# A change to a kernel

A Trainium2 kernel in raw Bass. Each change is traced through the code before it is run; then its result is given, and at the end why.

## The inputs

From the reference program:

~~~python
D_MODEL = 1024
BATCH = 1
SEQ = 1024
DEPTH = 2
EPS = 1e-6
D_ATT = D_MODEL // 2
D_HY = D_MODEL - D_ATT
ATT_HEADS = 4
ATT_V_DIM = D_ATT // ATT_HEADS
ATT_QK_DIM = ATT_V_DIM // 2
ROPE_DIM = ATT_QK_DIM // 4
ROPE_THETA = 500000.0
Q_BLOCK = 128
HY_SHORT_CONV = 3
HY_EMB_BANDS = 16
HY_EMB_DIM = 1 + 2 * HY_EMB_BANDS
HY_FILTER_FF = 64
HY_TARGET = 1e-2
HY_FAST_DECAY = 0.3
HY_SLOW_DECAY = 1.5
HY_MIN_DECAY = math.log(HY_TARGET) / HY_SLOW_DECAY
HY_MAX_DECAY = math.log(HY_TARGET) / HY_FAST_DECAY
IN_EVEN = 3 * D_ATT + 3 * D_HY
ML_HEADS = 4
ML_V_DIM = D_MODEL // ML_HEADS
ML_QK_DIM = ML_V_DIM // 2
ML_CHUNK = 128
SHORT_CONV = 3
ML_QK_W = 2 * ML_HEADS * ML_QK_DIM
IN_ODD = ML_QK_W + 2 * D_MODEL + 4 * ML_HEADS
N_GROUPS = 4
EXPERTS_PER_GROUP = 8
N_EXPERTS = N_GROUPS * EXPERTS_PER_GROUP
TOP_K = 2
D_EXPERT = D_MODEL // 2
MOE_BLOCK = 128
N_EVEN = (DEPTH + 1) // 2
N_ODD = DEPTH // 2
kernel_name = 'hybrid_diffattn_hyena_mlstm_hmoe_encoder'
~~~

The reference program's inputs, by name, type and shape:

~~~text
x: float32 [1, 1024, 1024]
mix_norm: float32 [2, 1024]
ffn_norm: float32 [2, 1024]
ev_w_in: float32 [1, 1024, 3072]
ev_q_norm: float32 [1, 64]
ev_k_norm: float32 [1, 64]
ev_lam_q1: float32 [1, 64]
ev_lam_k1: float32 [1, 64]
ev_lam_q2: float32 [1, 64]
ev_lam_k2: float32 [1, 64]
ev_subln: float32 [1, 128]
ev_hy_conv_w: float32 [1, 3, 1536]
ev_hy_conv_b: float32 [1, 1536]
ev_hy_f_w1: float32 [1, 33, 64]
ev_hy_f_b1: float32 [1, 64]
ev_hy_f_freq: float32 [1, 64]
ev_hy_f_w2: float32 [1, 64, 64]
ev_hy_f_b2: float32 [1, 64]
ev_hy_f_w3: float32 [1, 64, 1024]
ev_hy_skip: float32 [1, 512]
ev_w_out: float32 [1, 1024, 1024]
od_w_in: float32 [1, 1024, 3088]
od_conv_w: float32 [1, 3, 1024]
od_conv_b: float32 [1, 1024]
od_gate_b: float32 [1, 16]
od_out_norm: float32 [1, 1024]
od_w_out: float32 [1, 1024, 1024]
moe_wg: float32 [2, 1024, 4]
moe_bg: float32 [2, 4]
moe_we: float32 [2, 1024, 32]
moe_be: float32 [2, 32]
moe_w1: float32 [2, 32, 1024, 512]
moe_w3: float32 [2, 32, 1024, 512]
moe_w2: float32 [2, 32, 512, 1024]
~~~

## The kernel

This version passes the check below. Parts that the changes do not touch are left out, as marked.

~~~python
from contextlib import ExitStack
import numpy as np
import concourse.bass as bass
from concourse import mybir
F32 = mybir.dt.float32
F32R = mybir.dt.float32r
I32 = mybir.dt.int32
ALU = mybir.AluOpType
ACT = mybir.ActivationFunctionType
AX = mybir.AxisListType.X
P = 128
D = 1024
T = 1024
NT = T // P
KD = D // P
HALF = 512
EPS = 1e-6
AH = 4
DK = 64
DV = 128
ROPE = 16
NC = 2 * AH
HC = 512 // P
FF = 64
EMB = 33
NF = 4
MH = 4
MV = 256
MVA = MV + 1
GROWS = 36
NEG = -1e30
KSCALE = 128 ** -0.5
NG = 4
EG = 8
NE = NG * EG
# ... lines 36 to 52 left out
def build(nc, I, out):
    ctx = ExitStack()
    with ctx:
# ... lines 56 to 68 left out
        def take(n):
            assert n <= POOL, n
            return pool[:n]
# ... lines 72 to 79 left out
        def sb(stack, name, shape, dt=F32, side=None):
            return stack.enter_context(nc.sbuf_tensor(name, shape, dt, side=side))
# ... lines 82 to 89 left out
        ident = sb(ctx, "ident", [P, P])
# ... lines 91 to 96 left out
        psum = ctx.enter_context(nc.psum_tensor("psum", [P, 8, 512], F32))
# ... lines 98 to 139 left out
        def rest_of(out, whole, high):
            return nc.vector.tensor_tensor(out, whole, high.bitcast(F32), ALU.subtract)
        def split_product(dst, lhs, rhs, start, stop):
            nc.tensor.matmul(dst, lhs[0], rhs[0], start=start, stop=False)
            nc.tensor.matmul(dst, lhs[0], rhs[1], start=False, stop=False)
            return nc.tensor.matmul(dst, lhs[1], rhs[0], start=False, stop=stop)
        @phase
        def first_norm(src, gain):
            (gain_in, squared, mean_ok, root_ok, recip_ok, xn_ok, tr_lo, tr_hi, copied_lo, copied_hi) = take(10)
            x_in = pool[10:10 + NT // 2]
            with ExitStack() as st:
# ... lines 151 to 158 left out
                with nc.Block() as block:
# ... lines 160 to 189 left out
                        def move(j):
                            dve.wait_ge(tr_hi, j + 1)
                            nc.vector.tensor_copy(xnT[:, 4:8, j * P:(j + 1) * P],
                                                  psum[:, 2 * (j % 4) + 1, :].rearrange("p (k t) -> p k t", k=4)
                                                  ).then_inc(copied_hi, 1)
# ... lines 195 to 208 left out
                    def _(pe):
                        pe.wait_ge(consts_in, 16)
                        for j in range(NT):
# ... lines 212 to 220 left out
                                    last.then_inc(tr_lo, 1)
# ... lines 222 to 230 stand in the diff
                qn = sb(st, "qn", [P, 3, 512])
# ... lines 232 to 238 left out
                STEPS = 2 * NT
                def tile(j):
                    return xnT[:, :, j * P:(j + 1) * P]
                with nc.Block() as block:
# ... lines 243 to 250 left out
                    def _(pe):
                        def turn(i):
# ... lines 253 to 258 stand in the diff
                            last.then_inc(turned, 1)
                        for i in range(3 * NT):
                            c, j = divmod(i, NT)
                            pe.wait_ge(x_rest, i + 1)
# ... lines 263 to 277 left out
                    def _(act):
                        def split_w(c):
                            chunk_wait(act, S_ATT + c)
                            for half in range(2):
                                ks = slice(4 * half, 4 * half + 4)
                                nc.scalar.copy(wH[:, c % 2, ks, :], wide(S_ATT + c)[:, ks, :]).then_inc(w_high, 1)
                        def split_x(i):
                            if i < 3 * NT:
                                if i >= 2:
                                    act.wait_ge(proj, i - 1)
                                nc.scalar.copy(xH[:, i % 2, :, :], tile(i % NT)).then_inc(x_high, 1)
# ... lines 289 to 295 stand in the diff
                        split_w(0)
                        split_x(1)
                        split_w(1)
                        for i in range(STEPS):
# ... lines 300 to 305 left out
                            nc.scalar.activation(stat[:, 1, i % 2, :], stat[:, 0, i % 2, :], ACT.Sqrt,
                                                 scale=(64.0 if i < NT else 1.0)).then_inc(root_ok, 1)
# ... lines 308 to 319 left out
                    def _(dve):
                        did = Tally(chain)
                        def split_w(c):
                            for half in range(2):
                                ks = slice(4 * half, 4 * half + 4)
                                dve.wait_ge(w_high, 2 * c + half + 1)
                                rest_of(wide_rest(S_ATT + c)[:, ks, :], wide(S_ATT + c)[:, ks, :], wH[:, c % 2, ks, :]
                                        ).then_inc(w_rest, 1)
                        def split_x(i):
# ... lines 329 to 334 stand in the diff
                            dve.wait_ge(root_ok, i + 1)
                            n = did(nc.vector.reciprocal(stat[:, 2, i % 2, :], stat[:, 1, i % 2, :]))
# ... lines 337 to 365 left out
                        for i in range(STEPS):
# ... lines 367 to 369 left out
                            ).then_inc(summed, 1)
                            dve.wait_ge(summed, i + 1)
                            nc.vector.tensor_scalar(stat[:, 0, i % 2, :], stat[:, 2, i % 2, :], 1.0 / DK, EPS,
                                                    ALU.mult, ALU.add).then_inc(mean_ok, 1)
# ... lines 374 to 401 stand in the diff
                    return psum[:, b:b + 2, :].rearrange("p a b -> p (a b)")
                with nc.Block() as block:
                    @block.sync
                    def _(sp):
                        for n, name in enumerate(("ev_lam_q1", "ev_lam_q2", "ev_lam_k1", "ev_lam_k2")):
# ... lines 407 to 424 stand in the diff
                                if i:
                                    pe.wait_ge(wt_hi, i)
                            else:
# ... lines 428 to 470 stand in the diff
                            if u >= 4:
                                dve.wait_ge(expd, u - 3)
                            nc.vector.tensor_reduce(nmx[:, i % 2, c:c + 1], pair(u), AX, ALU.max, negate=True
                                                    ).then_inc(max_neg, 1)
# ... lines 475 to 538 stand in the diff
            (gain_in, gate_in0, gate_in1, squared, gated, mean_ok, root_ok, scaled, turned, copied,
             chain) = take(11)
            gate_in = (gate_in0, gate_in1)
            W = heads * width
            banks = W // 512
            with ExitStack() as st:
                sq = sb(st, f"sq_{name}", [P, 2, W])
                ss = sb(st, f"ss_{name}", [P, NT, heads])
                ms, sd, rs = (sb(st, f"{n}_{name}", [P, NT, heads]) for n in ("ms", "sd", "rs"))
                g_bc = sb(st, f"g_{name}", [P, W])
# ... lines 549 to 589 left out
                        def mean(j):
                            dve.wait_ge(squared, j + 1)
                            nc.vector.tensor_scalar(ms[:, j, :], ss[:, j, :], 1.0 / width, EPS, ALU.mult, ALU.add
                                                    ).then_inc(mean_ok, 1)
# ... lines 594 to 632 left out
        def out_phase(name, yT, yL, s0, xsrc, xdst, gain):
# ... lines 634 to 636 left out
            with ExitStack() as st:
# ... lines 638 to 642 left out
                ss, ms, sd, rs = (sb(st, f"{n}_out{name}", [P, NT]) for n in ("ss", "ms", "sd", "rs"))
# ... lines 644 to 648 left out
                with nc.Block() as block:
# ... lines 650 to 683 left out
                        def move(j):
                            act.wait_ge(tr_lo, j + 1)
                            nc.scalar.copy(xnT[:, 0:4, j * P:(j + 1) * P],
                                           psum[:, TURN, :].rearrange("p (k t) -> p k t", k=4)).then_inc(copied_lo, 1)
# ... lines 688 to 730 left out
                    def _(dve):
# ... lines 732 to 746 left out
                        def move(j):
                            dve.wait_ge(tr_hi, j + 1)
                            nc.vector.tensor_copy(xnT[:, 4:8, j * P:(j + 1) * P],
                                                  psum[:, TURN + 1, :].rearrange("p (k t) -> p k t", k=4)
                                                  ).then_inc(copied_hi, 1)
                        for i in range(STEPS):
# ... lines 753 to 768 left out
                            nc.vector.scalar_tensor_tensor(out=xn[:, j % 2, :], in0=x_all[:, j, :], scalar=rs[:, one],
                                                           in1=g_bc[:], op0=ALU.mult, op1=ALU.mult).then_inc(xn_ok, 1)
                            if j >= 2:
                                move(j - 2)
                        move(NT - 2)
# ... lines 774 to 788 stand in the diff
                def x_piece(n):
                    half, quad = divmod(n, 2)
                    return (slice(None), slice(4 * quad, 4 * quad + 4), slice(half * 512, (half + 1) * 512))
# ... lines 792 to 817 stand in the diff
                                    chunk_wait(act, S_HY + i // HC)
                                if i >= 2:
                                    act.wait_ge(proj, i - 1)
                                nc.scalar.copy(wH[:, i % 2, :, :], block_of(wide, i)).then_inc(w_high, 1)
                        split_w(0)
# ... lines 823 to 839 stand in the diff
                                rest_of(block_of(wide_rest, i), block_of(wide, i), wH[:, i % 2, :, :]
                                        ).then_inc(w_rest, 1)
                        split_w(0)
                        for n in range(4):
                            dve.wait_ge(x_high, n + 1)
                            rest_of(xnL[x_piece(n)], xnT[x_piece(n)], xnH[x_piece(n)]).then_inc(x_rest, 1)
                        split_w(1)
                        nc.vector.memset(up[:, :, 0:1], 0.0).then_inc(edges, 1)
# ... lines 848 to 855 stand in the diff
                            dve.wait_ge(padded, i + 1)
# ... lines 857 to 859 left out
                            m = did(nc.vector.scalar_tensor_tensor(out=a, in0=u[:, 1:T + 1], scalar=cw[:, n, 1:2],
# ... lines 861 to 872 stand in the diff
            (tab_in, lin, argued, waved, filt, decayed, mixed, normed, turned, moved, skipped, chain,
# ... lines 874 to 897 left out
                    def _(sp):
                        for t, src in ((zp[:], I["c_positions"]), (w1[:], I["hy_w1"]), (w2[:], I["hy_w2"]),
                                       (w3[:], I["hy_w3"]), (fb[:], I["hy_fb"]), (tneg[:], I["c_tneg"]),
                                       (delta[:], I["c_delta"].partition_broadcast(P)), (skip[:], I["hy_skip"])):
                            sp.dma_start(t, src).then_inc(tab_in, 16)
# ... lines 903 to 952 left out
                    def _(pool_e):
                        pool_e.wait_ge(patched, 2)
                        nc.gpsimd.memset(ab[0:1, 0, 1, :], 0.0).then_inc(mixed, 1)
# ... lines 956 to 1027 left out
        def even_tables(zT):
            both = zT[:].rearrange("p n c -> p (n c)").rearrange("p (s k m) -> p s k m", s=2, k=NF)
# ... lines 1030 to 1091 stand in the diff
                        terms = [
                            [(0, 0, 1), (1, 1, 1), (2, 2, -1), (3, 3, -1)],
                            [(0, 1, 1), (1, 0, 1), (2, 3, -1), (3, 2, -1)],
                            [(0, 2, 1), (1, 3, 1), (2, 0, 1), (3, 1, 1)],
# ... lines 1096 to 1114 stand in the diff
                                    zero = (2, 3) if s < 2 else (0, 1)
                                    for o in zero:
# ... lines 1117 to 1145 left out
                    def _(sp):
                        for s in (1, 3):
                            sp.dma_start(itab[:, s, :, :], I["c_idft"][s]).then_inc(tab_in, 16)
# ... lines 1149 to 1224 left out
                    def _(sp):
                        for dst, src in ((wr, I["r_w"][layer]), (br, I["r_b"][layer].partition_broadcast(P)),
                                         (cst, I["c_router"].partition_broadcast(P)), (tok, I["c_tok"])):
                            sp.dma_start(dst[:], src).then_inc(tab_in, 16)
# ... lines 1229 to 1768 left out
                ss, ms, sd, rs = (sb(st, f"{n}_re", [P, NT]) for n in ("ss", "ms", "sd", "rs"))
# ... lines 1770 to 1772 left out
                    def _(sp):
                        for j in range(NT):
                            sp.dma_start(x_all[:, j, :], rows[:, j, :]).then_inc(x_in[j], 16)
                            if j == 0:
                                sp.dma_start(g_bc[:], gain.partition_broadcast(P)).then_inc(gain_in, 16)
# ... lines 1778 to 1872 left out
                    def _(sp):
                        sp.dma_start(cw[:], I["ml_conv_w"]).then_inc(weights_in, 16)
                        sp.dma_start(cb[:], I["ml_conv_b"]).then_inc(weights_in, 16)
                        sp.dma_start(gw[:], I["ml_gate_w"]).then_inc(weights_in, 16)
                        refill(sp, S_ML, S_ML + 2, proj, 4)
# ... lines 1878 to 1968 left out
        def ml_project_vo(vA, xnH):
            (proj, evac, staged0, staged1, edges, w_high, w_rest) = take(7)
            staged = (staged0, staged1)
            with ExitStack() as st:
# ... lines 1973 to 1975 left out
                HEADS = 2 * MH
# ... lines 1977 to 1981 left out
                    def _(sp):
                        refill(sp, C0, S_OUT1, proj, 2 * NT)
# ... lines 1984 to 2028 left out
                    def _(dve):
                        nc.vector.memset(vA[:, :, :, MV:MVA], 1.0).then_inc(edges, 1)
                        for n in range(HEADS):
                            dve.wait_ge(w_high, n + 1)
                            rest_of(columns(wide_rest, n), columns(wide, n), wH[:, n % 2, :, :]).then_inc(w_rest, 1)
# ... lines 2034 to 2050 left out
                    def _(sp):
                        sp.dma_start(gb[:], I["ml_gate_b"]).then_inc(bias_in, 16)
# ... lines 2053 to 2309 left out
                end_phase()
# ... lines 2311 to 2328 stand in the diff
                hyena_filter(z, zT, hs, hd, hinv)
                Z = sb(hy, "Z", [P, 4, NF, 512])
# ... lines 2331 to 2335 left out
        hs = xnT[:].rearrange("p k t -> p (k t)").rearrange("p (j c) -> p j c", j=NT)
        with ExitStack() as ml:
            qkT = sb(ml, "ml_qkT", [P, 8, T])
            G = sb(ml, "ml_G", [P, NT, 4 * GROWS])
            with ExitStack() as proj:
                xnH = sb(proj, "xn_high1", [P, KD, T], F32R, side="right")
# ... lines 2342 to 2358 left out
                def _(sp):
                    for n in range(RING):
                        sp.wait_ge(chunk_in[n], 16 * issued[n])
def constants():
# ... lines 2363 to 2389 left out
    for par in range(2):
# ... lines 2391 to 2397 left out
    c["c_dft"] = np.ascontiguousarray(
        fwd.reshape(4, NF, P, NF, P).transpose(3, 2, 0, 1, 4)).astype(f)
# ... lines 2400 to 2407 stand in the diff
def layouts(a):
    r = {
# ... lines 2410 to 2416 left out
        "ev_subln": np.tile(a["ev_subln"], (AH, 1)).reshape(AH * DV),
# ... lines 2418 to 2435 left out
    for n, (src, at) in enumerate(((0, 0), (8, 32), (4, 0), (12, 32))):
# ... lines 2437 to 2456 left out
~~~

## The check

Each version is built for the chip and then run in the instruction-level simulator with its race detector on. The run must end, and the outputs must be finite and agree with the reference within bounds. A version can fail by a data race, a semaphore race, a deadlock, NaN or inf, wrong values, a read of memory that it has not written, or a refusal by the build. The simulator fills memory that was never written with NaN and refuses most reads of bytes that still belong to an earlier tile.

## Change 1, to the kernel above

~~~diff
--- before.py
+++ after.py
@@ -222,9 +222,9 @@
                             last.then_inc(tr_hi, 1)
                 end_phase()
         @phase
-        def attention_project(qkT, v):
+        def attention_project(q, kH, kL, v):
             (proj, qk_read, squared, summed, mean_ok, root_ok, normed, turned, qk_moved, v_copied, tab_in,
-             chain, x_high, x_rest, w_high, w_rest) = take(16)
+             chain, x_high, x_rest, w_high, w_rest, k_rest) = take(17)
             with ExitStack() as st:
                 sq = sb(st, "sq_qk", [P, 2, 512])
                 stat = sb(st, "stat_qk", [P, 3, 2, NC])
@@ -253,6 +253,8 @@
                             pe.wait_ge(normed, i + 1)
                             if i >= 2:
                                 pe.wait_ge(qk_moved, i - 1)
+                            if i >= NT + 2:
+                                pe.wait_ge(k_rest, i - NT - 1)
                             for h in range(AH):
                                 last = nc.tensor.transpose(psum[:, 4 + i % 2, h * P:(h + 1) * P],
                                                            qn[:, i % 3, h * P:(h + 1) * P], ident[:])
@@ -289,7 +291,7 @@
                         def move(i):
                             act.wait_ge(turned, i + 1)
                             c, j = divmod(i, NT)
-                            nc.scalar.copy(qkT[:, c, :, j * P:(j + 1) * P],
+                            nc.scalar.copy((kH if c else q)[:, :, j * P:(j + 1) * P],
                                            psum[:, 4 + i % 2, :].rearrange("p (h t) -> p h t", h=AH)
                                            ).then_inc(qk_moved, 1)
                         split_x(0)
@@ -329,6 +331,11 @@
                             if i < 3 * NT:
                                 dve.wait_ge(x_high, i + 1)
                                 rest_of(xL[:, i % 2, :, :], tile(i % NT), xH[:, i % 2, :, :]).then_inc(x_rest, 1)
+                        def move_rest(j):
+                            js = slice(j * P, (j + 1) * P)
+                            dve.wait_ge(qk_moved, NT + j + 1)
+                            rest_of(kL[:, :, js], psum[:, 4 + j % 2, :].rearrange("p (h t) -> p h t", h=AH),
+                                    kH[:, :, js]).then_inc(k_rest, 1)
                         def normalise(i):
                             c, j = divmod(i, NT)
                             q = qn[:, i % 3, :].rearrange("p (n d) -> p n d", d=DK)
@@ -374,28 +381,33 @@
                             split_x(i + 2)
                             if i:
                                 normalise(i - 1)
+                            if i >= NT + 3:
+                                move_rest(i - 3 - NT)
                             if i == NT:
                                 split_w(2)
                         normalise(STEPS - 1)
                         for j in range(NT):
                             split_x(STEPS + j + 2)
+                            if j < 3:
+                                move_rest(NT - 3 + j)
                 end_phase()
         @phase
-        def attention(qkT, v, o):
+        def attention(q, kH, kL, v, o):
             (scored, max_neg, expd, comb, turned_lo, turned_hi, wt_lo, wt_hi, summed, o_copied, lam_in, lam_ok,
-             chain) = take(13)
+             chain, q_high, q_rest) = take(15)
             with ExitStack() as st:
                 pr = sb(st, "probs", [P, 2, 2, T])
-                w = sb(st, "attn_w", [P, 2, T])
+                qH = sb(st, "q_high", [P, 2, P], F32R)
+                qL = sb(st, "q_rest", [P, 2, P], F32R)
                 wT = sb(st, "attn_wT", [P, 2, NT, P])
                 nmx = sb(st, "neg_max", [P, 2, 2])
                 l = sb(st, "row_sum", [P, 2, 2])
-                r = sb(st, "row_recip", [P, 2, 2])
+                r = sb(st, "row_recip", [P, AH * NT, 2])
+                ratio = sb(st, "row_ratio", [P, 2])
                 lam = sb(st, "lam", [P, 4, DK])
                 lp = sb(st, "lam_prod", [P, 2, DK])
                 ls = sb(st, "lam_sum", [P, 4])
                 STEPS = AH * NT
-                LAG = 2
                 TB, OB = 6, 7
                 def pair(u):
                     b = 2 * (u % 3)
@@ -407,18 +419,22 @@
                             sp.dma_start(lam[:, n, :], I[name].partition_broadcast(P)).then_inc(lam_in, 16)
                     @block.tensor
                     def _(pe):
-                        def scores(u):
-                            i, c = divmod(u, 2)
+                        def scores(i, half):
                             h, j = divmod(i, NT)
-                            if u >= 3:
-                                pe.wait_ge(expd, u - 2)
-                            rows = slice(c * DK, (c + 1) * DK)
-                            for half in range(2):
-                                last = nc.tensor.matmul(psum[:, 2 * (u % 3) + half, :],
-                                                        qkT[rows, 0, h, j * P:(j + 1) * P],
-                                                        qkT[rows, 1, h, half * 512:(half + 1) * 512],
-                                                        start=True, stop=True)
-                            last.then_inc(scored, 1)
+                            if half == 0:
+                                pe.wait_ge(q_rest, i + 1)
+                                if i >= 1:
+                                    pe.wait_ge(expd, 2 * i - 1)
+                            products = ((qH, kH), (qL, kH), (qH, kL))
+                            keys = slice(half * 512, (half + 1) * 512)
+                            for n, (qs, ks) in enumerate(products):
+                                for c in range(2):
+                                    rows = slice(c * DK, (c + 1) * DK)
+                                    u = 2 * i + c
+                                    last = nc.tensor.matmul(psum[:, 2 * (u % 3) + half, :], qs[rows, i % 2, :],
+                                                            ks[rows, h, keys], start=(n == 0), stop=(n == 2))
+                                    if half == 1 and n == 2:
+                                        last.then_inc(scored, 1)
                         def turn(i, half):
                             if half == 0:
                                 pe.wait_ge(comb, i + 1)
@@ -428,43 +444,54 @@
                                 pe.wait_ge(wt_lo, i + 1)
                             for k in range(4):
                                 last = nc.tensor.transpose(psum[:, TB, k * P:(k + 1) * P],
-                                                           w[:, i % 2, (4 * half + k) * P:(4 * half + k + 1) * P],
+                                                           pr[:, i % 2, 1, (4 * half + k) * P:(4 * half + k + 1) * P],
                                                            ident[:])
                             last.then_inc(turned_hi if half else turned_lo, 1)
-                        def values(i):
+                        def values(i, half):
                             h, j = divmod(i, NT)
-                            pe.wait_ge(wt_hi, i + 1)
-                            if i:
-                                pe.wait_ge(o_copied, i)
-                            for k in range(NT):
+                            if half == 0:
+                                pe.wait_ge(wt_hi, i + 1)
+                                if i >= 2:
+                                    pe.wait_ge(o_copied, i - 1)
+                            for k in range(4 * half, 4 * half + 4):
                                 last = nc.tensor.matmul(psum[:, OB, (i % 2) * DV:(i % 2 + 1) * DV], wT[:, i % 2, k, :],
                                                         v[:, k, h * DV:(h + 1) * DV], start=(k == 0), stop=(k == NT - 1))
-                            last.then_inc(summed, 1)
-                        for i in range(STEPS + LAG):
-                            late = i - LAG
-                            if late >= 0:
-                                turn(late, 0)
+                            if half:
+                                last.then_inc(summed, 1)
+                        for i in range(STEPS + 3):
                             if i < STEPS:
-                                scores(2 * i)
-                            if late >= 0:
-                                turn(late, 1)
-                            if i < STEPS:
-                                scores(2 * i + 1)
-                            if late >= 0:
-                                values(late)
+                                scores(i, 0)
+                                scores(i, 1)
+                            for half in range(2):
+                                if 0 <= i - 2 < STEPS:
+                                    turn(i - 2, half)
+                                if i >= 3:
+                                    values(i - 3, half)
+                    @block.gpsimd
+                    def _(pool_e):
+                        for i in range(STEPS):
+                            h, j = divmod(i, NT)
+                            b, piece = i % 2, q[:, h, j * P:(j + 1) * P]
+                            if i >= 2:
+                                pool_e.wait_ge(scored, 2 * i - 2)
+                            nc.gpsimd.tensor_copy(qH[:, b, :], piece).then_inc(q_high, 1)
+                            pool_e.wait_ge(q_high, i + 1)
+                            nc.gpsimd.tensor_tensor(qL[:, b, :], piece, qH[:, b, :].bitcast(F32), ALU.subtract
+                                                    ).then_inc(q_rest, 1)
                     @block.vector
                     def _(dve):
                         did = Tally(chain)
-                        dve.wait_ge(lam_in, 64)
-                        n = did(nc.vector.tensor_tensor(lp[:], lam[:, 0:2, :], lam[:, 2:4, :], ALU.mult))
-                        dve.wait_ge(chain, n)
-                        nc.vector.tensor_reduce(ls[:, 0:2], lp[:], AX, ALU.add).then_inc(lam_ok, 1)
-                        dve.wait_ge(lam_ok, 2)
-                        n = did(nc.vector.tensor_tensor(ls[:, 0:1], ls[:, 3:4], ls[:, 2:3], ALU.subtract))
-                        dve.wait_ge(chain, n)
-                        lam_init = 0.8 - 0.6
-                        n = did(nc.vector.tensor_scalar(ls[:, 1:2], ls[:, 0:1], -lam_init, None, ALU.add))
-                        dve.wait_ge(chain, n)
+                        def difference():
+                            dve.wait_ge(lam_in, 64)
+                            n = did(nc.vector.tensor_tensor(lp[:], lam[:, 0:2, :], lam[:, 2:4, :], ALU.mult))
+                            dve.wait_ge(chain, n)
+                            nc.vector.tensor_reduce(ls[:, 0:2], lp[:], AX, ALU.add).then_inc(lam_ok, 1)
+                            dve.wait_ge(lam_ok, 2)
+                            n = did(nc.vector.tensor_tensor(ls[:, 0:1], ls[:, 3:4], ls[:, 2:3], ALU.subtract))
+                            dve.wait_ge(chain, n)
+                            lam_init = 0.8 - 0.6
+                            n = did(nc.vector.tensor_scalar(ls[:, 1:2], ls[:, 0:1], -lam_init, None, ALU.add))
+                            dve.wait_ge(chain, n)
                         def row_max(u):
                             i, c = divmod(u, 2)
                             dve.wait_ge(scored, u + 1)
@@ -475,64 +502,58 @@
                         def combine(i):
                             b = i % 2
                             dve.wait_ge(expd, 2 * i + 2)
-                            n = did(nc.vector.reciprocal(r[:, b, :], l[:, b, :]))
+                            n = did(nc.vector.reciprocal(r[:, i, :], l[:, b, :]))
                             dve.wait_ge(chain, n)
-                            n = did(nc.vector.tensor_tensor(r[:, b, 1:2], r[:, b, 1:2], ls[:, 1:2], ALU.mult))
+                            n = did(nc.vector.scalar_tensor_tensor(out=ratio[:, b:b + 1], in0=l[:, b, 0:1],
+                                                                   scalar=ls[:, 1:2], in1=r[:, i, 1:2],
+                                                                   op0=ALU.mult, op1=ALU.mult))
                             dve.wait_ge(chain, n)
-                            n = did(nc.vector.tensor_scalar(pr[:, b, 1, :], pr[:, b, 1, :], r[:, b, 1:2], None, ALU.mult))
-                            dve.wait_ge(chain, n)
-                            if i >= 2:
-                                dve.wait_ge(turned_hi, i - 1)
-                            nc.vector.scalar_tensor_tensor(out=w[:, b, :], in0=pr[:, b, 0, :], scalar=r[:, b, 0:1],
-                                                           in1=pr[:, b, 1, :], op0=ALU.mult, op1=ALU.add
+                            nc.vector.scalar_tensor_tensor(out=pr[:, b, 1, :], in0=pr[:, b, 1, :], scalar=ratio[:, b:b + 1],
+                                                           in1=pr[:, b, 0, :], op0=ALU.mult, op1=ALU.add
                                                            ).then_inc(comb, 1)
-                        def move(i):
-                            dve.wait_ge(turned_hi, i + 1)
-                            if i >= 2:
-                                dve.wait_ge(summed, i - 1)
-                            nc.vector.tensor_copy(wT[:, i % 2, 4:8, :].rearrange("p k t -> p (k t)"), psum[:, TB, :]
-                                                  ).then_inc(wt_hi, 1)
-                        for i in range(STEPS + LAG):
+                        for i in range(STEPS + 1):
                             if i < STEPS:
                                 row_max(2 * i)
-                            if i >= LAG:
-                                move(i - LAG)
-                            if 1 <= i <= STEPS:
+                                row_max(2 * i + 1)
+                            if i == 1:
+                                difference()
+                            if i >= 1:
                                 combine(i - 1)
-                            if i < STEPS:
-                                row_max(2 * i + 1)
                     @block.scalar
                     def _(act):
-                        act.wait_ge(lam_ok, 1)
-                        nc.scalar.activation(ls[:, 2:4], ls[:, 0:2], ACT.Exp).then_inc(lam_ok, 1)
                         def expo(u):
                             i, c = divmod(u, 2)
                             act.wait_ge(max_neg, u + 1)
                             if i >= 2:
-                                act.wait_ge(comb, i - 1)
+                                act.wait_ge(turned_hi if c else comb, i - 1)
                             nc.scalar.activation(pr[:, i % 2, c, :], pair(u), ACT.Exp, bias=nmx[:, i % 2, c:c + 1],
                                                  accum_out=l[:, i % 2, c:c + 1]).then_inc(expd, 1)
-                        def move(i):
-                            act.wait_ge(turned_lo, i + 1)
+                        def move(i, half):
+                            act.wait_ge(turned_hi if half else turned_lo, i + 1)
                             if i >= 2:
                                 act.wait_ge(summed, i - 1)
-                            nc.scalar.copy(wT[:, i % 2, 0:4, :].rearrange("p k t -> p (k t)"), psum[:, TB, :]
-                                           ).then_inc(wt_lo, 1)
+                            nc.scalar.copy(wT[:, i % 2, 4 * half:4 * half + 4, :].rearrange("p k t -> p (k t)"),
+                                           psum[:, TB, :]).then_inc(wt_hi if half else wt_lo, 1)
                         def keep(i):
                             h, j = divmod(i, NT)
                             act.wait_ge(summed, i + 1)
-                            nc.scalar.copy(o[:, j, h * DV:(h + 1) * DV], psum[:, OB, (i % 2) * DV:(i % 2 + 1) * DV]
-                                           ).then_inc(o_copied, 1)
-                        for i in range(STEPS + LAG):
-                            if i >= LAG:
-                                move(i - LAG)
+                            nc.scalar.activation(o[:, j, h * DV:(h + 1) * DV], psum[:, OB, (i % 2) * DV:(i % 2 + 1) * DV],
+                                                 ACT.Copy, scale=r[:, i, 0:1]).then_inc(o_copied, 1)
+                        for i in range(STEPS + 3):
+                            late = i - 2
+                            if 0 <= late < STEPS:
+                                move(late, 0)
                             if i < STEPS:
                                 expo(2 * i)
-                            if i >= LAG + 1:
-                                keep(i - LAG - 1)
+                            if 0 <= late < STEPS:
+                                move(late, 1)
                             if i < STEPS:
                                 expo(2 * i + 1)
-                        keep(STEPS - 1)
+                            if i == 0:
+                                act.wait_ge(lam_ok, 1)
+                                nc.scalar.activation(ls[:, 2:4], ls[:, 0:2], ACT.Exp).then_inc(lam_ok, 1)
+                            if i >= 3:
+                                keep(i - 3)
                 end_phase()
         @phase
         def head_norm(name, o, heads, width, gain, post, gate, yT):
@@ -774,15 +795,22 @@
                         move(NT - 1)
                 end_phase()
         @phase
-        def hyena_project(z, yT, xnH):
-            (proj, padded, convolved, weights_in, edges, chain, x_high, x_rest, w_high, w_rest) = take(10)
+        def hyena_project(z, yT, xnH, o, gain, post):
+            (proj, padded, convolved, weights_in, edges, chain, x_high, x_rest, w_high, w_rest,
+             gain_in, squared, mean_ok, root_ok, scaled, turned, copied) = take(17)
             with ExitStack() as st:
+                sq = sb(st, "sq_att", [P, 2, AH * DV])
+                ss, ms, sd, rs = (sb(st, f"{n}_att", [P, NT, AH]) for n in ("ss", "ms", "sd", "rs"))
+                g_bc = sb(st, "g_att", [P, AH * DV])
                 up = sb(st, "u_padded", [P, 2, T + 2])
                 acc = sb(st, "conv_acc", [P, 2, T])
                 cw = sb(st, "hy_conv_w", [P, 3 * HC, 3])
                 cb = sb(st, "hy_conv_b", [P, 3 * HC])
                 wH = sb(st, "w_high_hy", [P, 2, KD, P], F32R)
                 STEPS = 3 * HC
+                TURN = 6
+                def head(h):
+                    return slice(h * DV, (h + 1) * DV)
                 def block_of(w, i):
                     c, ct = divmod(i, HC)
                     return w(S_HY + c)[:, :, ct * P:(ct + 1) * P]
@@ -792,26 +820,52 @@
                 with nc.Block() as block:
                     @block.sync
                     def _(sp):
+                        sp.dma_start(g_bc[:], gain.partition_broadcast(P)).then_inc(gain_in, 16)
                         sp.dma_start(cw[:], I["hy_conv_w"]).then_inc(weights_in, 16)
                         sp.dma_start(cb[:], I["hy_conv_b"]).then_inc(weights_in, 16)
                         refill(sp, S_HY, S_OUT0, proj, HC)
                     @block.tensor
                     def _(pe):
+                        def turn(j):
+                            pe.wait_ge(scaled, j + 1)
+                            if j >= 2:
+                                pe.wait_ge(copied, j - 1)
+                            for k in range(AH):
+                                last = nc.tensor.transpose(psum[:, TURN + j % 2, k * P:(k + 1) * P],
+                                                           o[:, j, k * P:(k + 1) * P], ident[:])
+                            last.then_inc(turned, 1)
                         for i in range(STEPS):
                             pe.wait_ge(w_rest, i + 1)
-                            if i >= 4:
-                                pe.wait_ge(padded, i - 3)
+                            if i >= 3:
+                                pe.wait_ge(padded, i - 2)
                             for half in range(2):
                                 ts = slice(half * 512, (half + 1) * 512)
                                 for k in range(KD):
                                     if i == 0 and k % 4 == 0:
                                         pe.wait_ge(x_rest, 2 * half + k // 4 + 1)
-                                    last = split_product(psum[:, 2 * (i % 4) + half, :],
+                                    last = split_product(psum[:, 2 * (i % 3) + half, :],
                                                          (wH[:, i % 2, k, :], block_of(wide_rest, i)[:, k, :]),
                                                          (xnH[:, k, ts], xnL[:, k, ts]), k == 0, k == KD - 1)
                             last.then_inc(proj, 1)
+                            if i < NT:
+                                turn(i)
                     @block.scalar
                     def _(act):
+                        def squares(j):
+                            if j >= 2:
+                                act.wait_ge(squared, j - 1)
+                            for h in range(AH):
+                                ins = nc.scalar.activation(sq[:, j % 2, head(h)], o[:, j, head(h)], ACT.Square,
+                                                           accum_out=ss[:, j, h:h + 1])
+                            ins.then_inc(squared, 1)
+                        def root(j):
+                            act.wait_ge(mean_ok, j + 1)
+                            nc.scalar.activation(sd[:, j, :], ms[:, j, :], ACT.Sqrt).then_inc(root_ok, 1)
+                        def move(j):
+                            act.wait_ge(turned, j + 1)
+                            nc.scalar.copy(yT[:, 0:4, j * P:(j + 1) * P],
+                                           psum[:, TURN + j % 2, :].rearrange("p (k t) -> p k t", k=4)
+                                           ).then_inc(copied, 1)
                         def split_w(i):
                             if i < STEPS:
                                 if i % HC == 0:
@@ -823,17 +877,38 @@
                         for n in range(4):
                             nc.scalar.copy(xnH[x_piece(n)], xnT[x_piece(n)]).then_inc(x_high, 1)
                         split_w(1)
+                        squares(0)
+                        squares(1)
+                        root(0)
                         for i in range(STEPS):
                             act.wait_ge(proj, i + 1)
                             if i >= 2:
                                 act.wait_ge(convolved, i - 1)
                             nc.scalar.copy(up[:, i % 2, 1:T + 1],
-                                           psum[:, 2 * (i % 4):2 * (i % 4) + 2, :].rearrange("p a b -> p (a b)")
+                                           psum[:, 2 * (i % 3):2 * (i % 3) + 2, :].rearrange("p a b -> p (a b)")
                                            ).then_inc(padded, 1)
                             split_w(i + 2)
+                            if i + 2 < NT:
+                                squares(i + 2)
+                            if i + 1 < NT:
+                                root(i + 1)
+                            if i < NT:
+                                move(i)
                     @block.vector
                     def _(dve):
                         did = Tally(chain)
+                        def mean(j):
+                            dve.wait_ge(squared, j + 1)
+                            nc.vector.tensor_scalar(ms[:, j, :], ss[:, j, :], 1.0 / DV, EPS, ALU.mult, ALU.add
+                                                    ).then_inc(mean_ok, 1)
+                        def scale(j):
+                            dve.wait_ge(root_ok, j + 1)
+                            dve.wait_ge(chain, did(nc.vector.reciprocal(rs[:, j, :], sd[:, j, :])))
+                            for h in range(AH):
+                                ins = nc.vector.scalar_tensor_tensor(out=o[:, j, head(h)], in0=o[:, j, head(h)],
+                                                                     scalar=rs[:, j, h:h + 1], in1=g_bc[:, head(h)],
+                                                                     op0=ALU.mult, op1=ALU.mult)
+                            ins.then_inc(scaled, 1)
                         def split_w(i):
                             if i < STEPS:
                                 dve.wait_ge(w_high, i + 1)
@@ -848,8 +923,14 @@
                         nc.vector.memset(up[:, :, T + 1:T + 2], 0.0).then_inc(edges, 1)
                         dve.wait_ge(edges, 2)
                         dve.wait_ge(weights_in, 32)
+                        dve.wait_ge(gain_in, 16)
+                        dve.wait_ge(chain, did(nc.vector.tensor_scalar(g_bc[:], g_bc[:], post, None, ALU.mult)))
+                        mean(0)
+                        scale(0)
                         for i in range(STEPS):
                             split_w(i + 2)
+                            if i + 1 < NT:
+                                mean(i + 1)
                             c, ct = divmod(i, HC)
                             n = (2 - c) * HC + ct
                             a, u = acc[:, i % 2, :], up[:, i % 2, :]
@@ -861,12 +942,15 @@
                                                                    in1=a, op0=ALU.mult, op1=ALU.add))
                             dve.wait_ge(chain, m)
                             dst = (z[:, ct, :], a, yT[:, 4 + ct, :])[c]
+                            if c == 2:
+                                dve.wait_ge(turned, NT)
                             nc.vector.scalar_tensor_tensor(out=dst, in0=u[:, 2:T + 2], scalar=cw[:, n, 2:3],
                                                            in1=a, op0=ALU.mult, op1=ALU.add).then_inc(convolved, 1)
                             if c == 1:
                                 dve.wait_ge(convolved, i + 1)
-                                nc.vector.tensor_tensor(z[:, ct, :], z[:, ct, :], a, ALU.mult).then_inc(chain, 1)
-                                did.n += 1
+                                did(nc.vector.tensor_tensor(z[:, ct, :], z[:, ct, :], a, ALU.mult))
+                            if i + 1 < NT:
+                                scale(i + 1)
                 end_phase()
         @phase
         def hyena_filter(z, zT, hs, hd, hinv):
@@ -1030,62 +1114,62 @@
             return both[:, 0, :, :], both[:, 1, :, :]
         @phase
         def hyena_forward(zT, hs, hd, Z):
-            (copied, row_moved, mixed, used, chain, early) = take(6)
-            BUFS = 4
+            (done, copied, mixed, chain, early) = take(5)
+            BUFS = 2
             piece_ins = pool[8:8 + BUFS]
             with ExitStack() as st:
                 tab = sb(st, "dft_tables", [P, BUFS, NF, P])
+                K = sb(st, "filter_freq", [P, 4, 512])
                 acc = sb(st, "freq_acc", [P, 4, 512])
                 tmp = sb(st, "freq_tmp", [P, 4, 512])
-                mid = sb(st, "filter_at_512", [1, 512])
                 PIECES = NF * 4
+                mid = Z[0:1, 0, NF - 1, :]
+                def order_of(n, what):
+                    return 2 * n + what + (n >= 3)
+                MID = 6
+                RESULTS = 2 * PIECES + 1
                 with nc.Block() as block:
                     @block.sync
                     def _(sp):
-                        for n in range(2 * PIECES):
+                        for n in range(PIECES):
                             if n >= BUFS:
-                                sp.wait_ge(used, n - BUFS + 1)
-                            kt, t = divmod(n % PIECES, 4)
+                                sp.wait_ge(done, order_of(n - BUFS, 1) + 1 + (n - BUFS == 2))
+                            kt, t = divmod(n, 4)
                             sp.dma_start(tab[:, n % BUFS, :, :], I["c_dft"][kt, :, t, :, :]
                                          ).then_inc(piece_ins[n % BUFS], 16)
+                        sp.wait_ge(done, RESULTS)
                         for n, tables in enumerate(even_tables(zT)):
                             sp.dma_start(tables, I["c_idft"][2 * n]).then_inc(early, 16)
                         sp.wait_ge(early, 32)
                     @block.tensor
                     def _(pe):
-                        def transform(n, dst, src, cols=slice(None)):
+                        def transform(n, r, src, rows=slice(None)):
                             par = n % 2
+                            if r >= 8:
+                                pe.wait_ge(copied, r - 7)
                             for m in range(NF):
-                                last = nc.tensor.matmul(dst, tab[:, n % BUFS, m, cols], src[:, par * NF + m, :],
-                                                        start=(m == 0), stop=(m == NF - 1))
-                            return last
+                                last = nc.tensor.matmul(psum[rows, r % 8, :], tab[:, n % BUFS, m, rows],
+                                                        src[:, par * NF + m, :], start=(m == 0), stop=(m == NF - 1))
+                            last.then_inc(done, 1)
                         for n in range(PIECES):
                             pe.wait_ge(piece_ins[n % BUFS], 16 * (n // BUFS + 1))
-                            if n >= 8:
-                                pe.wait_ge(copied, n - 7)
-                            transform(n, psum[:, n % 8, :], zT).then_inc(used, 1)
-                        for q in range(PIECES):
-                            n = PIECES + q
-                            kt, t = divmod(q, 4)
-                            pe.wait_ge(piece_ins[n % BUFS], 16 * (n // BUFS + 1))
-                            if q < 8:
-                                pe.wait_ge(copied, PIECES - 7 + q)
-                            elif t == 0:
-                                pe.wait_ge(mixed, kt - 1)
-                            if q == 4:
-                                pe.wait_ge(row_moved, 1)
-                            last = transform(n, psum[:, 4 * (kt % 2) + t, :], hs if t < 2 else hd)
-                            if q == 2:
-                                pe.wait_ge(copied, PIECES)
-                                last = transform(n, psum[0:1, 4, :], hs, slice(0, 1))
-                            last.then_inc(used, 1)
+                            transform(n, order_of(n, 0), zT)
+                            transform(n, order_of(n, 1), hs if n % 4 < 2 else hd)
+                            if n == 2:
+                                transform(n, MID, hs, slice(0, 1))
                     @block.scalar
                     def _(act):
+                        def keep(r, dst, rows=slice(None)):
+                            act.wait_ge(done, r + 1)
+                            nc.scalar.copy(dst, psum[rows, r % 8, :]).then_inc(copied, 1)
                         for n in range(PIECES):
-                            act.wait_ge(used, n + 1)
-                            nc.scalar.copy(Z[:, n % 4, n // 4, :], psum[:, n % 8, :]).then_inc(copied, 1)
-                        act.wait_ge(used, PIECES + 3)
-                        nc.scalar.copy(mid[:], psum[0:1, 4, :]).then_inc(row_moved, 1)
+                            kt, t = divmod(n, 4)
+                            keep(order_of(n, 0), Z[:, t, kt, :])
+                            if t == 0 and kt:
+                                act.wait_ge(mixed, kt)
+                            keep(order_of(n, 1), K[:, t, :])
+                            if n == 2:
+                                keep(MID, mid, slice(0, 1))
                     @block.vector
                     def _(dve):
                         did = Tally(chain)
@@ -1096,19 +1180,16 @@
                             [(0, 3, 1), (1, 2, 1), (2, 1, 1), (3, 0, 1)],
                         ]
                         for kt in range(NF):
-                            dve.wait_ge(copied, PIECES)
-                            dve.wait_ge(row_moved, 1)
-                            dve.wait_ge(used, PIECES + 4 * kt + 4)
+                            dve.wait_ge(copied, order_of(4 * kt + 3, 1) + 1)
                             if kt:
                                 dve.wait_ge(mixed, kt)
-                            q, lo = mid[:], psum[0:1, 3, :]
+                            q, lo = mid, K[0:1, 3, :]
                             se, so = Z[0:1, 2, kt, :], Z[0:1, 3, kt, :]
                             for s in range(4):
                                 dst = acc if s == 0 else tmp
                                 for o in range(4):
                                     zi, ki, _s = terms[o][s]
-                                    n = did(nc.vector.tensor_tensor(dst[:, o, :], Z[:, zi, kt, :],
-                                                                    psum[:, 4 * (kt % 2) + ki, :],
+                                    n = did(nc.vector.tensor_tensor(dst[:, o, :], Z[:, zi, kt, :], K[:, ki, :],
                                                                     ALU.mult))
                                 dve.wait_ge(chain, n)
                                 if kt == 0:
@@ -2311,18 +2392,20 @@
         first_norm(I["x"], I["mix_norm"][0, :])
         with ExitStack() as mixer:
             with ExitStack() as att:
-                qkT = sb(att, "qkT", [P, 2, AH, T], side="right")
+                q = sb(att, "q_turned", [P, AH, T], side="right")
+                kH = sb(att, "k_high", [P, AH, T], F32R, side="right")
+                kL = sb(att, "k_rest", [P, AH, T], F32R, side="right")
                 v = sb(att, "v_att", [P, NT, 512], side="right")
-                attention_project(qkT, v)
+                attention_project(q, kH, kL, v)
                 yT, yL = sb_pair(mixer, "yT", [P, KD, T])
                 o = yT[:, 4:8, :].rearrange("p k t -> p (k t)").rearrange("p (j c) -> p j c", j=NT)
-                attention(qkT, v, o)
-                head_norm("att", o, AH, DV, I["ev_subln"], 1.0 - (0.8 - 0.6), None, yT)
+                attention(q, kH, kL, v, o)
             with ExitStack() as hy:
                 z = sb(hy, "z", [P, HC, T])
                 hinv = sb(hy, "hinv", [P, HC])
                 with ExitStack() as proj:
-                    hyena_project(z, yT, sb(proj, "xn_high", [P, KD, T], F32R, side="right"))
+                    hyena_project(z, yT, sb(proj, "xn_high", [P, KD, T], F32R, side="right"), o, I["ev_subln"],
+                                  1.0 - (0.8 - 0.6))
                 zT = sb(hy, "zT", [P, NT, 512])
                 both = xnT[:].rearrange("p k t -> p (k t)").rearrange("p (n c) -> p n c", c=512)
                 hs, hd = both[:, 0:NT, :], both[:, NT:2 * NT, :]
@@ -2400,8 +2483,9 @@
     inv = np.stack(cs) * (4.0 / 2048)
     inv[:, 0, :] /= 2
     c["c_idft"] = np.ascontiguousarray(inv.reshape(4, NF, P, 512).transpose(0, 2, 1, 3)).astype(f)
+    turn_of_partition = 16 * np.array([0, 4, 2, 6, 1, 5, 3, 7])[np.arange(P) % 8] + np.arange(P) // 8
     c["c_router"] = np.concatenate([
-        np.arange(NG, 0, -1), np.arange(EG, 0, -1), np.arange(NE), P * np.arange(1, 8), np.arange(P),
+        np.arange(NG, 0, -1), np.arange(EG, 0, -1), np.arange(NE), P * np.arange(1, 8), turn_of_partition,
         np.arange(NBLKP), np.arange(16)]).astype(f)
     c["c_tok"] = np.ascontiguousarray(np.arange(T).reshape(NT, P).T - EMPTY).astype(f)
     return c
~~~

### Trace

1. The hunks in order.
 - `attention_project`: `qkT` becomes `q`, `kH`, `kL`. `k_rest` is added (`take(17)`), with a new PE wait in `turn`, a new ACT destination, and DVE `move_rest` on banks 4 and 5.
 - `attention`: new `qH`, `qL`, `ratio`, a larger `r`, and `w` dropped. Scores become three products, q is split on GpSimd, `values` is cut into halves on bank 7, ACT does both `move` halves on bank 6, and `keep` scales.
 - `hyena_project`: takes over the attention head norm. Banks go from 0-7 to 0-5 for projection plus 6-7 for turns; seven semaphores are added.
 - `hyena_forward`: filter results go through SBUF `K`, numbered by `order_of`; two table buffers; `mid` sits in Z.
 - Call site: `head_norm("att", ...)` removed, tensors renamed.
 - `constants`: the last `arange(P)` but two becomes `turn_of_partition`.

2. `take` counts. `attention_project` names 11 + 6 = 17, `attention` 12 + 3 = 15, `hyena_project` 10 + 7 = 17, `hyena_forward` 5 with `piece_ins = pool[8:10]`. The names match. The value of `POOL` is left out.

3. `move_rest(j)`: does it read the right bank, and is the bank held? `move(i)` with i = 8 + j uses bank `4 + i % 2`; NT is even, so this equals `4 + j % 2`. DVE waits `qk_moved >= NT+j+1`, which is the ACT copy, so the two do not read one bank together. PE's `turn(10)` waits `k_rest >= 1`, rest 0, the last user of bank 4; `turn(15)` waits 6, rest 5. Operands are one PSUM and one SBUF input on VectorE, which is legal. Rests 0..4 run at i = 11..15 and 5, 6, 7 in the tail: eight in all.

4. Can that hang at the tail? `turn(15)` needs rest 5, issued after `split_x(18)`, which needs ACT's split after `proj >= 17`. The PE placement of `turn` is left out. However, `normalise(i)` already follows `split_x(i+3)`, which needs `proj >= i+2`; so in the middle of the loop every turn must already come after projection i+1. With that placement, projection 16 precedes `turn(15)`. No cycle is shown.

5. Attention, q split. Pool waits `scored >= 2i-2` for i >= 2: at i = 2 this is 2, both increments of step 0, so `qH[:,0]` and `qL[:,0]` are free. `q_high >= i+1` orders the copy before the subtraction, and PE waits `q_rest >= i+1`. All operands are SBUF, so GpSimd may touch them.

6. Score banks. Step i uses sets u = 2i and 2i+1. Set 2i+1 reuses that of u = 2i-2, needing `expd >= 2i-1`; the wait is exactly that. Within a step, row groups 0:64 and 64:128 alternate but target different banks (step 0: bank 0 and bank 2), so the row-tile hazard is avoided there; across steps, where a set is reused, the `expd` wait orders them. Each accumulation group owns its bank, start at n = 0.

7. Softmax arithmetic and pr reuse. `ratio` = l0·(−λ)/l1, then pr1·ratio + pr0, later times r0 = 1/l0 in `keep`: p0/l0 − λ·p1/l1, correct. `expo` on c = 0 waits `comb`, on c = 1 `turned_hi`, the last reader of each half. The lambda exchange: ACT waits `lam_ok` after `expo(1)`, and DVE's `difference` follows `row_max(3)`, whose scores(1) needs only `expd >= 1`. It closes.

8. Bank 7. `values` writes `psum[:, OB, (i % 2) * DV:...]`; `keep` reads the other parity's columns of the same bank. Before, PE waited `o_copied >= i`. Now: `if i >= 2: pe.wait_ge(o_copied, i - 1)`. So `values(1, 0)` has no `o_copied` wait at all, and `values(2, 0)` waits for 1, only `keep(0)`, not `keep(1)`. Is `keep(i-1)` ordered before `values(i, 0)` some other way?

9. ACT trip t = 3 issues `move(1,0)`, `expo(6)`, `move(1,1)`, `expo(7)`, `keep(0)`. PE trip 4 issues `scores(4)`, `turn(2,0)`, `values(1,0)`, `turn(2,1)`, `values(1,1)`.
 - `scores(4,0)` waits `expd >= 7`, which is `expo(6)`, before `keep(0)`.
 - `q_rest >= 5` leads back to `scored >= 6`, which is PE's own step 2.
 - `turn(2,0)` waits `comb >= 3` (DVE, from `expd >= 6`) and the kept wait `wt_hi >= 2`, which is `move(1,1)`, still ahead of `keep(0)`.
 - `values(1,0)` waits `wt_hi >= 2`, the same increment.
 None implies `keep(0)` finished. The first wait that does is `wt_lo >= 3` in `turn(2,1)`, after `values(1,0)` is issued.

10. In the other direction `keep(0)` waits `summed >= 1`, which comes from `values(0,1)`. So four matmuls into bank 7 columns 128:256 and the ACT read of bank 7 columns 0:128, all 128 partitions, are unordered. A middle trip, i = 16, repeats it: `values(16,0)` waits `o_copied >= 15`, while `keep(15)` gives 16. The Trainium skill's PSUM page says two engines on one bank and quadrant collide even at disjoint columns, and that guarding must go by bank, not address.

11. `hyena_project`. PE waits `padded >= i-2` with three bank pairs, correct; turns use banks 6, 7 with `copied >= j-1`, correct. At c = 2 DVE waits `turned >= 8` before overwriting o, and `turn(7)` needs `scale(7)`, issued at DVE trip 6: no cycle. ACT's reads of o precede through squared, mean and root. `g_bc` is waited for by `gain_in` and then by `chain`.

12. `hyena_forward`. Orders: n = 2 gives 4, 5, MID 6; n = 3 gives 7, 8; n = 15 ends at 32, RESULTS 33. Buffer 0 for n = 4 waits done 5+1+1 = 7, covering MID. `mid` lies in Z[0:1,0,3], overwritten at n = 12, after the n = 8 trip waited `mixed >= 2`. K is guarded by `mixed >= kt`. The `mixed` increment is left out.

13. `turn_of_partition` maps 0..127 one to one; its reader is left out, so nothing follows from it. Total space cannot be formed.

14. Weighing: the one fault followed to its end is bank 7, where PE writes while ScalarE may read, with no semaphore path between them from step 1 on. It does not depend on hidden lines. Every other place closes or is unprinted. The forecast is a race report, a PSUM bank conflict in `attention`.

Verdict before the run: it fails with a data race (chance of passing: 24 in 100).

### Result

The version failed with a data race.

~~~text
PsumBankConflict: PSUM bank conflict (core 0): PE WRITE(psum) and the earlier Activation READ(psum) both use PSUM bank 7, partitions 0-31, and nothing orders them: the earlier instruction is Activation instruction #117 and engine PE is only synchronized with Activation instructions through #115.
Prior Instruction I-3247 : ACT Activation wait:S[phase_sem8]>=1 out=[dt.float32@yT_set+4096:[[8192, 128], [1, 128]]] in=[dt.float32@psum_set+3584:[[4096, 128], [1, 128]], 0, dt.float32@row_recip_set:[[64, 128], [1, 1]], 0] func=ActivationFunctionType.Copy  update:S[phase_sem9]++1
Current Instruction I-1685 :  PE Matmult wait:S[phase_sem7]>=2 out=[dt.float32@psum_set+3712:[[4096, 128], [1, 128]]] in=[dt.float32@v_att_set:[[4096, 128], [1, 128]], dt.float32@attn_wT_set+1024:[[2048, 128], [1, 128]]] start_tensor_calc=True stop_tensor_calc=False tile_size=(128, 128) tile_position=(0, 0) 
~~~

## Trying a fix

Steps 8 to 10 found it. The PE write at psum_set+3712 behind phase_sem7 (wt_hi) >= 2 is values(1, 0); the Activation read at +3584 behind phase_sem8 (summed) >= 1 is keep(0). The missing o_copied >= 1 (phase_sem9) would order them, so o_copied >= i is to stand from i = 1.

~~~diff
--- before.py
+++ after.py
@@ -452,6 +452,6 @@
                             if half == 0:
                                 pe.wait_ge(wt_hi, i + 1)
-                                if i >= 2:
-                                    pe.wait_ge(o_copied, i - 1)
+                                if i:
+                                    pe.wait_ge(o_copied, i)
                             for k in range(4 * half, 4 * half + 4):
                                 last = nc.tensor.matmul(psum[:, OB, (i % 2) * DV:(i % 2 + 1) * DV], wT[:, i % 2, k, :],
~~~

Each values(i, 0) now follows keep(i - 1), the last reader of bank 7. That keep stands in ACT trip i + 2 and needs values(i - 1, 1) from PE trip i + 2, while the new wait stands in PE trip i + 3, so no cycle forms. No semaphore or space is added. The remaining risk is a later fault, in hyena_project, hyena_forward or left-out lines, that this stop hid. Chance of passing: 83 in 100.

The patched version passed the check.

The run confirms that the patched version passes; it was not run on a chip. The patch cures the fault and takes back one relaxed wait, giving up the overlap of `values(i, 0)` with `keep(i - 1)`. The printed code shows no other place to mend.

## Why change 1 failed

The deciding rule is on the Trainium skill's PSUM page: two engines on one bank and quadrant must be ordered, whatever the columns. Before the change, `if i:` with `pe.wait_ge(o_copied, i)` gave that order from step 1 on. On a chip an overlap of the two would be harmful: the page reports `PSUM_COLLISION` and wrong data for the colliding read.

The trace in hindsight. The forecast was right, by the true cause. Steps 8 to 10 decided it: the missing wait, the search for an indirect order through `expd`, `comb` and `wt_hi`, and the bank rule.

Steps 2, 4, 12 and 13 leaned on left-out lines: the size of `POOL`, where PE calls `turn`, the `mixed` increment, the reader of `turn_of_partition`. Step 4's order is inferred from the DVE loop. The patched version differs from the failing one only in the `o_copied` wait, so its pass settles those doubts for the simulator, and agrees with the closings in steps 3, 5 to 7 and 11. No second fault showed.

To carry over. When a wait on a double-buffered PSUM output is relaxed by one step, check whether the two buffers are columns of one bank in the same quadrants: a wait that protects the bytes does not keep the writing and reading engines apart there.
